# A change to a kernel

A Trainium2 kernel in Tile. Each change is traced through the code before it is run; then its result is given, and at the end why.

## The inputs

From the reference program:

~~~python
D_MODEL = 1024
BATCH = 1
SEQ = 2048
DEPTH = 1
DEC_BATCH = 1
DEC_SEQ = 32
PAST_LEN = 512
CHUNK = 64
N_GROUPS = 4
GROUP_WIDTH = D_MODEL // N_GROUPS
MIX_WIDTH = N_GROUPS * GROUP_WIDTH
CONV_WIDTH = 31
CONV_HIST = CONV_WIDTH - 1
RWKV_HEAD = 64
RWKV_HEADS = GROUP_WIDTH // RWKV_HEAD
DECAY_RANK = 32
AAA_RANK = 32
GATE_RANK = 64
POOL_WINDOWS = (2, 4, 8, 16)
POOL_GROUPS = len(POOL_WINDOWS)
POOL_CH = GROUP_WIDTH // POOL_GROUPS
POOL_HIST = max(POOL_WINDOWS) - 1
HEAD_DIM = 64
N_Q_HEADS = GROUP_WIDTH // HEAD_DIM
N_KV_HEADS = 2
GQA_GROUP = N_Q_HEADS // N_KV_HEADS
WINDOW = 128
WIN_CHUNKS = WINDOW // CHUNK
D_FF = -(-(8 * D_MODEL) // (3 * 256)) * 256
A_COLS = 2 * GROUP_WIDTH
B_COLS = 3 * GROUP_WIDTH + DECAY_RANK + AAA_RANK + GATE_RANK
C_COLS = GROUP_WIDTH
D_COLS = (N_Q_HEADS + 2 * N_KV_HEADS) * HEAD_DIM
IN_COLS = A_COLS + B_COLS + C_COLS + D_COLS
IN_SPLITS = (A_COLS, A_COLS + B_COLS, A_COLS + B_COLS + C_COLS)
RMS_EPS = 1e-6
LN_EPS = 1e-5
~~~

## The kernel

This version passes the check below. Parts that the changes do not touch are left out, as marked.

~~~python
import math
from contextlib import ExitStack
import concourse.bass as bass
import concourse.tile as tile
from concourse import mybir
from concourse.masks import make_identity
F32 = mybir.dt.float32
F32R = mybir.dt.float32r
BF16 = mybir.dt.bfloat16
AF = mybir.ActivationFunctionType
ALU = mybir.AluOpType
AX = mybir.AxisListType
PSUM = bass.MemoryType.PSUM
DRAM = bass.MemoryType.DRAM
ADD, SUB, MUL, MAX = ALU.add, ALU.subtract, ALU.mult, ALU.max
RMS_EPS = 1e-6
LN_EPS = 1e-5
GN_EPS = 64e-5
NEG = -1e30
class Seg:
    def __init__(self, name, T, PT, L, col):
        self.name, self.T, self.PT, self.L, self.col = name, T, PT, L, col
        self.NT = T // PT
        self.CPT = PT // L
        self.NC = T // L
def layer(tc, ins, outs):
    nc = tc.nc
    V, S, G, TE = nc.vector, nc.scalar, nc.gpsimd, nc.tensor
    x_p, x_s = ins["x_prompt"][0], ins["x_sample"][0]
    SEQ, D = x_p.shape
    DS = x_s.shape[0]
    KT = D // 128
# ... lines 33 to 36 left out
    DFF = w_gate.shape[1]
    NF = DFF // 128
    TB = 256
    NB = SEQ // TB
    SB = 1 if NB > 1 else 0
    ctx = ExitStack()
    XRB = 6
    PWP = 3000
    RSD = 1
    EVP = 3000
    OFF = {'R': 1000, 'Y': 1000}
    NQ = "sb"
    NT_ = ("mm",)
    PB0 = 90000
    SD = nc.scalar
    LOV = ()
    RP = ""
    YB = 1
    WHB = 3
    YT = "rk"
    KH = 8
    KI = 8
    KO = 4
    ORD = "ARnNBSOPLCYD"
    AO = "qgc,gqc".split(",")
    ORDS = "ARnNBSOPLCYD,ARPDCLOY".split(",")
    RI = 1
    CB = 2
    AUB = 2
    M = V if 1 else G
    LV0 = [[int(y) for y in x] for x in "0,13".split(",")]
    HG = 2
    NFE = 2
    FNP = 1000
    SEP = 0
    T2 = "gg,gt,ktok,btok,vtok".split(",")
    LWT = "ee"
    DLY = dict(zip("RPCLO", (int(x) for x in "10001")))
    PG = "syk"
    GB = 2
    AB = 2
    BB = 1
    TRB = 2
    ZB = 1
    R1P = "at"
    SCP = "at"
    def mm3(out, ah, al, bh, bl, first, last, more=False):
        TE.matmul(out, ah, bh, start=first, stop=False, skip_group_check=more)
        TE.matmul(out, ah, bl, start=False, stop=False, skip_group_check=more)
        TE.matmul(out, al, bh, start=False, stop=last, skip_group_check=more)
    def mm2(out, ahl, bh, bl, first, last):
        TE.matmul(out, ahl, bh, start=first, stop=False)
        TE.matmul(out, ahl, bl, start=False, stop=last)
    def add2(acc, ps):
        V.tensor_tensor(acc, acc, ps[0:DS], op=ADD)
        V.tensor_tensor(acc, acc, ps[DS:2 * DS], op=ADD)
    dpool = ctx.enter_context(tc.tile_pool(name="dram", bufs=1, space=DRAM))
    x2d = dpool.tile([SEQ + DS, D], F32, name="x2d")
    cp = ctx.enter_context(tc.tile_pool(name="cp", bufs=1))
    ident = cp.tile([128, 128], F32, name="ident")
    make_identity(getattr(nc, "_nc", nc), ident)
    nhalf = cp.tile([128, 12], F32, name="nhalf")
    G.memset(nhalf, -0.5)
    def rsqrt(out, in_, scale, eps):
        n = in_.shape[-1]
        with tc.high_priority(offset=PWP):
            (V if RSD else G).tensor_scalar(out, in_, scale, eps, op0=MUL, op1=ADD)
            G.tensor_tensor(out, out, nhalf[: in_.shape[0], :n], op=ALU.pow)
    def norm_prep(psq, sts, xts, gbc, outs=None):
        n = len(xts)
        R = max(r for _, r in xts)
# ... lines 108 to 117 left out
    def norm_tr(pst, xn, rows, hi, lo, cols):
        for g in range(KT // 4):
            ps = pst[g % len(pst)]([128, 4, 128], "xps")
            for j in range(4):
                k = 4 * g + j
                TE.transpose(ps[:, j, :rows], xn[:rows, k * 128:(k + 1) * 128], ident[:rows, :rows])
            h = hi[:, 4 * g:4 * g + 4, cols:cols + rows]
            with tc.high_priority(offset=EVP):
                S.activation(h, ps[:, :, :rows], AF.Copy)
                V.tensor_tensor(lo[:, 4 * g:4 * g + 4, cols:cols + rows], ps[:, :, :rows], h.bitcast(F32), op=SUB)
    p1 = ExitStack()
    c1 = p1.enter_context(tc.tile_pool(name="c1", bufs=1, side="left"))
    b3 = p1.enter_context(tc.tile_pool(name="b3", bufs=2, side="left"))
    p0 = ExitStack()
    pmm = p1.enter_context(tc.tile_pool(name="pmm", bufs=3, space=PSUM, side="left"))
    ppx = p1.enter_context(tc.tile_pool(name="ppx", bufs=8 - 3, space=PSUM, side="right"))
    b1 = p0.enter_context(tc.tile_pool(name="b1", bufs=1, side="right"))
    b2 = p0.enter_context(tc.tile_pool(name="b2", bufs=2, side="right"))
    b4 = p0.enter_context(tc.tile_pool(name="b4", bufs=1, side="right"))
    PSB = {"nx": 1, "rk": 2, "at": 2}
    def px(shape, name, tag="nx"):
        return ppx.tile(shape, F32, tag=tag, name=name, bufs=PSB[tag])
    def sbj(shape, name):
        return b2.tile(shape, BF16, tag="junk", name=name, bufs=1)
    PS = {"sb": sbj, "mm": lambda shape, name: pmm.tile(shape, F32, tag="mm", name=name)}
    for t_ in PSB:
        PS[t_] = lambda shape, name, t=t_: px(shape, name, t)
    gmix = cp.tile([128, D], F32, tag="gm", name="gmix")
    with tc.high_priority(offset=99000):
        nc.sync.dma_start(gmix, ins["norm_mix_g"].partition_broadcast(128).rearrange("p a d -> p (a d)"))
    rows = b2.tile([128, 2, TB], F32, tag="kt", name="rows", bufs=1)[:, 0, 0:128]
    spec = {}
    at = 0
    def vec(name, ap, n):
        nonlocal at
        SD.dma_start(rows[at:at + n], ap)
        spec[name] = (at, n)
        at += n
    def flat(name):
        t = ins[name]
        if len(t.shape) == 3:
            t = t.rearrange("o a b -> o (a b)")
        return t.rearrange("o (a p) -> (o a) p", p=128)
# ... lines 161 to 174 left out
    pv = c1.tile([128, at], F32, name="pv")
    V.tensor_copy(pv, pvp[:, :at])
    def P(name, j=0):
        a, n = spec[name]
        return pv[:, a + j:a + j + 1]
    def PR(name):
        a, n = spec[name]
        return pv[:, a:a + n]
    def derived(name, src, scale, add=0.0):
        n = spec[src][1]
        t = c1.tile([128, n], F32, name="d_" + name)
        V.tensor_scalar(t, PR(src), scale, add, op0=MUL, op1=ADD)
        return t
# ... lines 188 to 198 left out
    lw2 = c1.tile([128, 256], F32, name="lw2")
# ... lines 200 to 202 left out
    pw = c1.tile([128, 2, 128], F32, name="pw")
# ... lines 204 to 207 left out
    sinks = c1.tile([128, 4], F32, name="sinks")
    SD.dma_start(sinks, ins["attn_sinks"].partition_broadcast(128).rearrange("p a d -> p (a d)"))
    gkb = c1.tile([128, 64], F32, name="gkb")
    SD.dma_start(gkb, ins["attn_k_norm"].partition_broadcast(128).rearrange("p a d -> p (a d)"))
    bones = c1.tile([128, 128], F32, name="bones")
    M.memset(bones, 0.0)
    ind = c1.tile([128, 2, 4], F32, name="ind")
# ... lines 215 to 217 left out
        for hp in range(2):
            M.memset(ind[64 * e:64 * e + 64, hp, 2 * hp + e:2 * hp + e + 1], 1.0)
    half = c1.tile([128, 2], F32, name="half")
# ... lines 221 to 223 left out
    def tri_mask(name, blocks, L):
        t = c1.tile([blocks * L, 2 * L], F32, name=name)
        M.memset(t, 1.0)
        for c in range(blocks):
            for j, op in ((0, ALU.is_gt), (1, ALU.is_ge)):
                v = t[c * L:(c + 1) * L, j * L:(j + 1) * L]
                G.affine_select(v, v, pattern=[[1, L]], compare_op=op, fill=0.0, base=0, channel_multiplier=-1)
        return t
    amask = c1.tile([128, 4], F32, name="amask")
# ... lines 233 to 235 left out
    WINS = (2, 4, 8, 16)
    invw = c1.tile([128, 2], F32, name="invw")
    icnt = c1.tile([128, 2, 15], F32, name="icnt")
# ... lines 239 to 244 left out
    xpat = b2.tile([128, 8, 4, 8], F32, tag="t1", name="xpat", bufs=1)
# ... lines 246 to 250 left out
    xinit = c1.tile([128, 8, 32], F32, name="xinit")
# ... lines 252 to 254 left out
    for sg in (seg_p, seg_s):
        sg.mask = tri_mask("tri" + sg.name, sg.CPT, sg.L)
        n = sg.NC * (sg.L + 1)
        sg.d0 = c1.tile([128, n], F32, name="d0" + sg.name)
        M.memset(sg.d0, 1.0)
        M.memset(sg.d0.rearrange("p (a b) -> p a b", b=sg.L + 1)[:, :, 0:1], 0.0)
        sg.st = []
        for i in range(2):
            t = c1.tile([128, 2, 128], F32, name=f"st{sg.name}{i}")
            M.memset(t, 0.0)
            sg.st.append(t)
        sg.si = 0
    seg_p.z = c1.tile([128, 8, 128], F32, name="zbd")
    M.memset(seg_p.z, 0.0)
    if SEP:
        seg_s.z = c1.tile([DS, 8, DS], F32, name="zbds")
# ... lines 271 to 274 left out
    for i in range(CB):
        t = c1.tile([128, 4, 128], F32, name=f"cbd{i}")
        M.memset(t, 0.0)
        cbd.append(t)
    kt_s = c1.tile([128, 128 + DS], F32, name="kt_s")
    ck = b2.tile([128, 128], F32, tag="lnh", name="ck", bufs=1)
    SD.dma_start(ck, ins["cache_k"][0, 0].rearrange("t h d -> t (h d)"))
    vc_s = c1.tile([128, 2, 64], F32, name="vc_s")
    SD.dma_start(vc_s, ins["cache_v"][0, 0])
    ps = px([128, 128], "ckp")
# ... lines 285 to 288 left out
    sin = b2.tile([128, 2, 128], F32, tag="yo", name="sin", bufs=1)
# ... lines 290 to 293 left out
    ps = px([128, 2, 128], "sinp")
    for hp in range(2):
        TE.transpose(ps[:, hp, :], sin[:, hp, :], ident)
    V.tensor_copy(seg_s.st[0], ps)
    hist = b2.tile([32, 512], F32, tag="au", name="hist", bufs=AUB)
# ... lines 299 to 304 left out
    gb_s = c1.tile([128, 2, 30 + DS], F32, name="gb_s")
    uc_s = c1.tile([128, 2, 15 + DS], F32, name="uc_s")
    V.tensor_scalar(gb_s[:, :, 0:30], hps[:, 0, :, 0:30], 2.0, None, op0=MUL)
    V.tensor_copy(uc_s[:, :, 0:15], hps[:, 1, :, 0:15])
    carry = {s.name: c1.tile([128, 7], F32, name="carry" + s.name) for s in (seg_p, seg_s)}
    ktb = c1.tile([128, 128 + TB], F32, name="ktb")
    cuc = c1.tile([128, 2, 15], F32, name="cuc")
# ... lines 312 to 316 left out
    def load_unit(key, dma, n):
        parts = []
        if key in kept:
            while keep:
                nc.sync.dma_start(*keep.pop(0))
            for j in range(0, KT, 4):
                hl = b3.tile([128, 2, 4, 256], F32R, tag="whl", name="whl", bufs=WHB)
# ... lines 324 to 326 left out
        kept[key] = dpool.tile([KT // 4, 128, 2, 4, n], F32, name="wk_" + key)
        dv = LV0[nun[0]] if nun[0] < len(LV0) else LOV
        nun[0] += 1
        for j in range(0, KT, 4):
            hl = b3.tile([128, 2, 4, 256], F32R, tag="whl", name="whl", bufs=WHB)
            for i in range(4):
                raw = b3.tile([128, 256], F32, tag="xr", name="wraw", bufs=XRB)
# ... lines 334 to 342 left out
        return lambda k, w: (parts[k // 4][:, 0, k % 4, w], parts[k // 4][:, 1, k % 4, w])
    def load_win(c0, n):
        return load_unit(f"i{c0}", lambda r, k: nc.sync.dma_start(r[:, :n], w_in[k * 128:k * 128 + 128, c0:c0 + n]), n)
    ysx = c1.tile([128, 8, 2 * DS], F32R, name="ysx")
    ys_s = {m: (ysx[:, 2 * i:2 * i + 2, :DS], ysx[:, 2 * i:2 * i + 2, DS:]) for i, m in enumerate("abcd")}
    res_s = {}
    def yy(sg, ys):
        return ys_s if sg is seg_s else ys
    def rs(sg, res):
        return res_s if sg is seg_s else res["p"]
    def at_block(sg, b, o):
        return sg is seg_p or b == min(SB + DLY[o], NB - 1)
    def sgs(b, o):
        return [sg for sg in (seg_p, seg_s) if at_block(sg, b, o)]
    def segs(b):
        return [seg_p, seg_s] if b == SB else [seg_p]
    def norm_load(b):
        out = []
        for sg in segs(b):
            xts = []
            for i in range(sg.NT):
                xt = b1.tile([128, D], F32, tag="xt", name="xt", bufs=2)
# ... lines 365 to 367 left out
            st = b2.tile([128, 4, 2], F32, tag="xst", name="xst")
# ... lines 369 to 371 left out
    def norm(b, xn):
        xh = b1.tile([128, KT, TB + DS], F32R, tag="xh", name="xh")
        xl = b1.tile([128, KT, TB + DS], F32R, tag="xl", name="xl")
        for sg, xts in zip(segs(b), xn):
            for i, (xt, rows) in enumerate(xts):
                norm_tr([PS[x] for x in NT_], xt, rows, xh, xl, sg.col + i * 128)
        return xh, xl
    def transposed(b, xh, xl, res, c0, nm, evac):
        W = TB + DS if b == SB else TB
        wt = load_win(c0, nm * 128)
        pss = {}
        for k0 in range(0, KT, KH):
            for m in range(nm):
                if k0 == 0:
                    pss[m] = pmm.tile([128, 512], F32, tag="mm", name="pj")
# ... lines 387 to 393 left out
    def proj_b(b, xh, xl):
        res = {}
        for sg in segs(b):
            n = sg.name
            pool = b1 if sg is seg_s else b2
            rk = b1.tile([128, 4, sg.T], F32, tag="rk" + n, name="rk" + n, bufs=1)
            vv = b1.tile([128, 2, sg.T], F32, tag="vv" + n, name="vv" + n, bufs=2 if sg is seg_p else 1)
            la = b1.tile([128, 1, sg.T], F32, tag="la" + n, name="la" + n, bufs=1)
# ... lines 402 to 409 left out
        def ev_b(j0):
            def f(sg, r, m, ps):
                j = j0 + m
                u = b2.tile([128, sg.T + 1], F32, tag="u" + sg.name, name="u", bufs=2)
                cr = carry[sg.name][:, j:j + 1]
                S.activation(u[:, 1:], ps, AF.Copy)
                V.tensor_copy(u[:, 0:1], cr)
                x1 = r["rk"][:, j, :] if j < 4 else r["vv"][:, j - 4, :] if j < 6 else r["la"][:, 0, :]
                S.activation(x1, ps, AF.Copy, scale=omu[:, j:j + 1])
                V.scalar_tensor_tensor(x1, u[:, 0:sg.T], P("mu", j), x1, op0=MUL, op1=ADD)
                V.tensor_copy(cr, u[:, sg.T:sg.T + 1])
            return f
# ... lines 422 to 425 left out
    def proj(b, res, xh, xl):
        for sg in segs(b):
# ... lines 428 to 430 left out
            else:
                gb = b2.tile([128, 2, 30 + sg.T], F32, tag="gb" + n, name="gb" + n)
                uc = b2.tile([128, 2, 15 + sg.T], F32, tag="uc" + n, name="uc" + n, bufs=1)
            qkv = [b1.tile([128, 512], F32, tag="qkv", name="qkv" + n, bufs=2) for _ in range(sg.NT)]
# ... lines 435 to 444 left out
        def qkv_half(half_, c0):
            wt = load_win(c0, 256)
            pss = {}
            for k0, sg, i in ((k0, sg, i) for k0 in range(0, KT, KI) for sg in segs(b) for i in range(sg.NT)):
                if k0 == 0:
                    pss[sg.name, i] = pmm.tile([128, 512], F32, tag="mm", name="pjd")
# ... lines 451 to 457 left out
        def ev_gate(sg, r, m, ps):
            S.activation(r["gb"][:, m, 30:], ps, AF.Tanh, scale=0.5)
        def ev_val(sg, r, m, ps):
            V.scalar_tensor_tensor(r["gb"][:, m, 30:], r["gb"][:, m, 30:], 1.0, ps, op0=ADD, op1=MUL)
        def ev_c(sg, r, m, ps):
            S.activation(r["uc"][:, m, 15:], ps, AF.Copy)
            if sg is seg_p:
                V.tensor_copy(cuc[:, m], r["uc"][:, m, sg.T:])
# ... lines 466 to 475 left out
    def split_out(y, sg, yh, yl, j, src):
        h = yh[:, j, 0:sg.T]
        S.activation(h, src, AF.Copy)
        (G if "s" in PG else V).tensor_tensor(yl[:, j, 0:sg.T], src, h.bitcast(F32), op=SUB)
    def conv(sg, r, yh, yl):
        n, T = sg.name, sg.T
        gb = r["gb"]
        acc = b2.tile([128, 2, T], F32, tag="pa", name="acc" + n, bufs=3)
        for c in range(2):
            if sg is seg_s:
                for t in range(0, T, 16):
                    pr = b2.tile([128, 16, 31], F32, tag="pa", name="cpr", bufs=3)
# ... lines 488 to 496 left out
        flat = b2.tile([128, 512], F32, tag="lnh", name="lnh" + n, bufs=1)
        hh = flat[:, 0:2 * T].rearrange("p (c t) -> p c t", c=2)
        yn = flat.rearrange("p (i c) -> p i c", i=2)
        th = b2.tile([128, 2, T], F32, tag="pa", name="lnt" + n, bufs=3)
        PT, NT = sg.PT, sg.NT
        pa = px([128, NT, 256], "lna")
        st = b2.tile([128, 4, NT], F32, tag="lnst", name="lnst")
        bn = b2.tile([128, NT, 6], F32, tag="lnbn", name="lnbn")
# ... lines 505 to 520 left out
        V.scalar_tensor_tensor(hh, th, 1.0, hh, op0=ADD, op1=MUL)
        for c in range(2):
            split_out(None, sg, yh, yl, c, hh[:, c, :])
    def pool(sg, r, yh, yl, first):
        n, T = sg.name, sg.T
        uc = r["uc"]
        N = T + 15
        s1 = b2.tile([128, 2, N], F32, tag="pa", name="s1" + n, bufs=3)
        s2 = b2.tile([128, 2, N], F32, tag="pa", name="s2" + n, bufs=3)
        d = b2.tile([128, 2, T], F32, tag="pa", name="pd" + n, bufs=3)
# ... lines 531 to 540 left out
        ps = px([128, 2, T], "pps")
# ... lines 542 to 546 left out
    def attn_prep(sg, b, r):
        PT, NT = sg.PT, sg.NT
        samp = sg is seg_s
        st = b4.tile([128, 2, NT, 6], F32, tag="ast" + sg.name, name="ast", bufs=1)
        qns = []
        for i in range(NT):
            qkv = r["qkv"][i]
            qn = b4.tile([128, 8, 64], F32, tag="aqn", name="aqn", bufs=2)
            S.activation(qn[:PT, 0:6, :].rearrange("p h d -> p (h d)"), qkv[:PT, 0:384], AF.Square)
            V.tensor_reduce(st[:PT, 0, i, :], qn[:PT, 0:6, :], axis=AX.X, op=ADD)
            qns.append(qn)
        rsqrt(st[:PT, 1].rearrange("p i h -> p (i h)"), st[:PT, 0].rearrange("p i h -> p (i h)"), 1.0 / 64, RMS_EPS)
        vts = []
        for i, qn in enumerate(qns):
# ... lines 561 to 567 left out
            if last:
                ko = b4.tile([128, 2, 64], F32, tag="aqt", name="ko", bufs=1)
# ... lines 570 to 573 left out
            if not samp:
                vt = b4.tile([128, 128], F32, tag="avt", name="avt", bufs=3)
                S.activation(vt, qkv[:, 384:512], AF.Copy)
                vts.append(vt)
        r.update(qns=qns, vts=vts)
    def attn(sg, b, i, r, yh, yl):
        n, PT = sg.name, sg.PT
# ... lines 581 to 583 left out
        st = b4.tile([128, 12], F32, tag="ast2", name="ast2", bufs=1)
        tp = px([128, 3, 128], "atp", "at")
        for g in range(2):
            TE.transpose(tp[:, g, :PT], qn[:PT, 2 * g:2 * g + 2, :].rearrange("p h d -> p (h d)"), ident[:PT, :PT])
        TE.transpose(tp[:, 2, :PT], qn[:PT, 4:6, :].rearrange("p h d -> p (h d)"), ident[:PT, :PT])
        qt = b4.tile([128, 2, 128], F32, tag="aqt", name="aqt", bufs=1)
        S.activation(qt[:, :, :PT], tp[:, 0:2, :PT], AF.Copy, scale=gq8[:, 0:1])
        if samp:
            ktr, k0, c0, NK = kt_s, 128, 0, 128 + PT
        else:
            if i == 0:
                if gi:
                    S.activation(ktb[:, 0:128], ktb[:, TB:TB + 128], AF.Copy)
            ktr, k0 = ktb, 128 + i * 128
            c0 = k0 - 128 if gi else k0
            NK = k0 + 128 - c0
        V.tensor_scalar(ktr[:, k0:k0 + PT], tp[:, 2, :PT], P("gk"), None, op0=MUL)
        pr = b4.tile([128, 4, 256], F32, tag="apr", name="apr", bufs=1)
        for kv in range(2):
            sp = px([128, 2, 256], "asp", "at")
            o = slice(64 * kv, 64 * kv + 64)
            for g in range(2):
                TE.matmul(sp[:PT, g, :NK], qt[o, g, :PT], ktr[o, c0:c0 + NK], start=True, stop=True)
            if samp:
                V.tensor_copy(pr[:PT, 2 * kv:2 * kv + 2, :NK], sp[:PT, :, :NK])
            else:
                V.tensor_tensor(pr[:PT, 2 * kv:2 * kv + 2, :NK].rearrange("p g (a k) -> p g a k", k=64),
                                sp[:PT, :, :NK].rearrange("p g (a k) -> p g a k", k=64),
                                amask[:, 4 - NK // 64:].unsqueeze(1).unsqueeze(3).to_broadcast([128, 2, NK // 64, 64]), op=ADD)
        V.tensor_reduce(st[:PT, 0:4], pr[:PT, :, :NK], axis=AX.X, op=MAX)
        V.tensor_tensor(st[:PT, 0:4], st[:PT, 0:4], sinks[:PT], op=MAX)
        V.tensor_tensor(st[:PT, 4:8], sinks[:PT], st[:PT, 0:4], op=SUB)
        V.tensor_scalar(st[:PT, 0:4], st[:PT, 0:4], -1.0, None, op0=MUL)
        sm = b4.tile([128, 8], F32, tag="asm", name="asm", bufs=1)
        S.activation(sm[:PT, 4:8], st[:PT, 4:8], AF.Exp)
        for h in range(4):
            S.activation(pr[:PT, h, :NK], pr[:PT, h, :NK], AF.Exp, bias=st[:PT, h:h + 1], accum_out=sm[:PT, h:h + 1])
        V.tensor_tensor(st[:PT, 8:12], sm[:PT, 0:4], sm[:PT, 4:8], op=ADD)
        V.reciprocal(st[:PT, 8:12], st[:PT, 8:12])
        for h in range(4):
            S.activation(pr[:PT, h, :NK], pr[:PT, h, :NK], AF.Copy, scale=st[:PT, 8 + h:9 + h])
        if samp:
            vcur = qkv
            parts = [(0, 128, lambda kv: vc_s[:, kv, :]), (128, PT, lambda kv: vcur[:PT, 384 + 64 * kv:448 + 64 * kv])]
        else:
            vt = r["vts"][i]
            parts = [(NK - 128, 128, lambda kv: vt[:, 64 * kv:64 * kv + 64])]
            if NK == 256:
                vp = vprev[0]
                parts = [(0, 128, lambda kv: vp[:, 64 * kv:64 * kv + 64])] + parts
            vprev[0] = vt
        ot = px([128, 2, 128], "aot", "at")
        for kv in range(2):
            tpp = px([128, 2, 2, 128], "aptp", "at")
            pt = b4.tile([128, 2, 2, 128], F32, tag="apt", name="apt", bufs=1)
            for j, (k0, kn, vf) in enumerate(parts):
                for g in range(2):
                    TE.transpose(tpp[:kn, j, g, :PT], pr[:PT, 2 * kv + g, k0:k0 + kn], ident[:PT, :PT])
                S.activation(pt[:kn, j, :, :PT], tpp[:kn, j, :, :PT], AF.Copy)
            for j, (k0, kn, vf) in enumerate(parts):
                TE.matmul(ot[64 * kv:64 * kv + 64, :, :PT], vf(kv), pt[:kn, j, :, :PT], start=j == 0, stop=j == len(parts) - 1)
        cs = slice(i * 128, i * 128 + PT)
        h = yh[:, :, cs]
        S.activation(h, ot[:, :, :PT], AF.Copy)
        V.tensor_tensor(yl[:, :, cs], ot[:, :, :PT], h.bitcast(F32), op=SUB)
    def rtile(sg, shape, tag, bufs=1):
        if sg is seg_s and SEP and tag in ("ar", "bt", "kt", "tr", "kr", "gate", "bonus", "yo"):
            tag, bufs = tag + "s", 1
        return b2.tile(shape, F32, tag=tag, name=tag + sg.name, bufs=bufs)
    def rwkv_prep(sg, r):
        n, T, L, NC, PT = sg.name, sg.T, sg.L, sg.NC, sg.PT
        rk, vv, la = r["rk"], r["vv"], r["la"][:, 0, :]
        def tl(shape, tag, bufs=1):
            return rtile(sg, shape, tag, bufs)
        lat = la
        S.activation(lat[0:32], la[0:32], AF.Tanh)
        S.activation(lat[64:128], la[64:128], AF.Tanh, scale=0.5)
        V.tensor_scalar(lat[64:128], lat[64:128], 0.5, 0.5, op0=MUL, op1=ADD)
        lw = tl([128, 2, NC, L + 1], LWT)
        G.memset(lw[:, :, :, 0:1], 0.0)
        tw, ta, gate = tl([128, 2, T], "t1"), tl([128, 2, T], "t3"), tl([128, 2, T], "gate", GB)
        for nm, o in (("pw", slice(0, 32)), ("pa", slice(32, 64)), ("pg", slice(64, 128))):
            ps = px([128, 2, T], nm, R1P)
            for hp in range(2):
                TE.matmul(ps[:, hp, :], lw2[o, hp * 128:hp * 128 + 128], lat[o], start=True, stop=True)
            if nm == "pg":
                S.activation(gate, ps, AF.Copy)
                continue
            for hp in range(2):
                S.activation((tw if nm == "pw" else ta)[:, hp, :], ps[:, hp, :], AF.Tanh, scale=0.5,
                             bias=(hw0 if nm == "pw" else ha0)[:, hp:hp + 1])
        e2 = 0.5 * math.exp(-0.5)
        V.tensor_scalar(lw[:, :, :, 1:], tw.rearrange("p a (c l) -> p a c l", l=L), -e2, -e2, op0=MUL, op1=ADD)
        cb = tl([128, 2, NC, L + 1], "t2")
        for hp in range(2):
# ... lines 679 to 686 left out
        S.activation(ex, cmv, AF.Exp)
        S.activation(ei, cmv, AF.Exp, scale=-1.0)
        sq = tl([128, 2, T], "t2")
        kmod = tl([128, 2, T], "t4")
        ar = tl([128, 2, 2, T], "ar", AB)
        bt = tl([128, 2, T], "bt", BB)
        kt = tl([128, 2, T], "kt", BB)
        def ch(t):
            return t.rearrange("p (c l) -> p c l", l=L)
        for hp in range(2):
            k = rk[:, 2 + hp, :]
            S.activation(sq[:, hp, :], k, AF.Square, scale=P("kk", hp))
            V.tensor_scalar(kmod[:, hp, :], ta[:, hp, :], hka[:, hp:hp + 1], omka[:, hp:hp + 1], op0=MUL, op1=ADD)
            V.scalar_tensor_tensor(ch(ar[:, hp, 0, :]), ch(k), nkk[:, hp:hp + 1], ex[:, hp, :, 0:L], op0=MUL, op1=MUL)
            V.scalar_tensor_tensor(ta[:, hp, :], ta[:, hp, :], 1.0, k, op0=ADD, op1=MUL)
            V.scalar_tensor_tensor(ch(bt[:, hp, :]), ch(ta[:, hp, :]), hkk[:, hp:hp + 1], ei[:, hp, :, 1:], op0=MUL, op1=MUL)
            V.tensor_tensor(ch(ar[:, hp, 1, :]), ch(rk[:, hp, :]), ex[:, hp, :, 1:], op=MUL)
        (G if "k" in PG else V).tensor_tensor(kmod, kmod, rk[:, 2:4, :], op=MUL)
        for hp in range(2):
            (G if "t" in PG else V).tensor_tensor(ch(kt[:, hp, :]), ch(kmod[:, hp, :]), ei[:, hp, :, 1:], op=MUL)
            V.scalar_tensor_tensor(kmod[:, hp, :], rk[:, hp, :], P("rk", hp), kmod[:, hp, :], op0=MUL, op1=MUL)
        pbn = px([128, 2, T], "pbn", R1P)
        for hp in range(2):
            TE.matmul(pbn[:, hp, :], bones, kmod[:, hp, :], start=True, stop=True)
        bonus = tl([128, 2, T], "bonus", GB)
        V.tensor_tensor(bonus, pbn, vv, op=MUL)
# ... lines 713 to 717 left out
        V.tensor_copy(dd[:, :, NC - 1:NC], ex[:, :, NC - 1:NC, L])
        pn = px([128, sg.NT, 4], "pn", R1P)
        for i in range(sg.NT):
            for hp in range(2):
# ... lines 722 to 729 left out
        for i in range(sg.NT):
# ... lines 731 to 741 left out
            for e in range(2):
                for hp in range(2):
                    V.scalar_tensor_tensor(tr[:PT, 2 * hp + e, :], sc[e][:PT, hp, 0, :], n2[:PT, i, 2 * hp + e:2 * hp + e + 1],
                                           sg.mask, op0=MUL, op1=MUL)
                V.tensor_tensor(kr[:PT, :, e, :], sc[e][:PT, :, 1, :], sg.mask.unsqueeze(1).to_broadcast([PT, 2, 2 * L]), op=MUL)
            tds = td[:PT, 4 * i:4 * i + 4, :]
            if L == 64:
                V.tensor_scalar(tds, tr[:PT, :, 0:32], half[:PT, 0:1], None, op0=MUL)
                V.scalar_tensor_tensor(tds, tr[:PT, :, 32:64], half[:PT, 1:2], tds, op0=MUL, op1=ADD)
            else:
                V.tensor_copy(tds, tr[:PT, :, 0:32])
            trs.append(tr)
            krs.append(kr)
        tp = tl([128, 32, 32], "ee")
        V.transpose(tp[:PT].rearrange("p a b -> p (a b)"),
# ... lines 757 to 771 left out
        for q in range(PT // 32):
            pq = slice(32 * q, 32 * q + 32)
            V.transpose(z[pq, :, 32 * q:32 * q + 32].rearrange("p q (r m) -> p r m q", m=4), xx[pq].rearrange("p a b -> p (a b)"))
        r.update(ar=ar, bt=bt, kt=kt, trs=trs, krs=krs, z=z, n2=n2, dd=dd, e0=e0, gate=gate, bonus=bonus)
    def rwkv(sg, b, r, last):
        n, T, L, NC, PT = sg.name, sg.T, sg.L, sg.NC, sg.PT
        ar, bt, kt, trs, krs, z, n2, dd, e0, gate, bonus, vv = (r[k] for k in (
            "ar", "bt", "kt", "trs", "krs", "z", "n2", "dd", "e0", "gate", "bonus", "vv"))
        def tl(shape, tag, bufs=1):
            return rtile(sg, shape, tag, bufs)
        sc_ = sg.st[sg.si]
        s0 = sg.st[1 - sg.si]
        for hp in range(2):
            V.tensor_scalar(s0[:, hp, :], sc_[:, hp, :], e0[:, hp:hp + 1], None, op0=MUL)
        sg.si = 1 - sg.si
        yo = tl([128, 2, T], "yo")
        yns = []
        vs = [None] * sg.NT
        def scan(i):
            tr, kr, kk_, bk_, vt, gg, gt = vs[i]
            wp = px([128, 2, 128], "wp", "rk")
            ww = tl([128, 4, 64], "ww")
            yp = px([128, 2, 128], "yp", "rk")
            for c in range(sg.CPT):
                g = i * sg.CPT + c
                o = slice(c * L, (c + 1) * L)
                s0 = sg.st[sg.si]
                s1 = sg.st[1 - sg.si]
                sg.si = 1 - sg.si
                sd = tl([128, 2, 128], "sd")
                for hp in range(2):
                    TE.matmul(wp[o, hp, :], gt[:, hp, o], s0[:, hp, :], start=True, stop=True)
                    S.activation(sd[:, hp, :], s0[:, hp, :], AF.Copy, scale=dd[:, hp, g:g + 1])
                V.tensor_tensor(ww[o], wp[o].rearrange("p a (e v) -> p (a e) v", v=64), gg[o, 1], op=ADD)
                pp_ = px([128, 2, 64], "pp", "rk")
                for hp in range(2):
                    for src, rhs, st, sp in ((bk_, ww, True, False), (kk_, vt, False, True)):
                        for e in range(2):
                            TE.matmul(pp_[64 * e:64 * e + 64, hp, :], src[o, 2 * hp + e, :], rhs[o, 2 * hp + e, :], start=st, stop=sp)
                for hp in range(2):
                    for e in range(2):
                        q = slice(64 * e, 64 * e + 64)
                        V.scalar_tensor_tensor(s1[q, hp, q], pp_[q, hp, :], dd[q, hp, g:g + 1], sd[q, hp, q], op0=MUL, op1=ADD)
                for hp in range(2):
                    TE.matmul(yp[o, hp, :], ar[:, hp, 1, g * L:(g + 1) * L], s0[:, hp, :], start=True, stop=False)
                    for e in range(2):
                        h = 2 * hp + e
                        w = slice(64 * e, 64 * e + 64)
                        TE.matmul(yp[o, hp, w], tr[o, h, L:2 * L], ww[o, h, :], start=False, stop=False)
                        TE.matmul(yp[o, hp, w], kr[o, hp, e, L:2 * L], vt[o, h, :], start=False, stop=e == 1)
            st = tl([128, 4, 8], "gst", 2)
            rs = tl([128, 8], "grs", 2)
            yn = tl([128, 4, 64], "gyn", 2)
            yv = yp[:PT].rearrange("p a (e v) -> p (a e) v", v=64)
            for h in range(4):
                V.bn_stats(st[:PT, h, 0:6], yv[:, h, :])
                V.bn_aggr(st[:PT, h, 6:8], st[:PT, h, 0:6])
            rsqrt(rs[:PT, 0:4], st[:PT, :, 7], 1.0, GN_EPS)
            V.scalar_tensor_tensor(rs[:PT, 4:8], st[:PT, :, 6], -1.0, rs[:PT, 0:4], op0=MUL, op1=MUL)
            for h in range(4):
                S.activation(yn[:PT, h, :], yv[:, h, :], AF.Identity, scale=rs[:PT, h:h + 1], bias=rs[:PT, 4 + h:5 + h])
            yns.append(yn)
        def local(i):
            tok = slice(i * PT, (i + 1) * PT)
            tr, kr = trs[i], krs[i]
            ta_ = px([128, 2, 256], "tka", "rk")
            for hp in range(2):
                w = slice(128 * hp, 128 * hp + 128)
                TE.transpose(ta_[:PT, 0, w], ar[:, hp, 0, tok], ident)
                TE.transpose(ta_[:PT, 1, w], kt[:, hp, tok], ident)
            au = tl([128, 2, 4, 64], "au", AUB)
            S.activation(au[:PT, 0], ta_[:PT, 0, :].rearrange("p (h k) -> p h k", k=64), AF.Copy)
            kk_ = tl([128, 4, 64], "ktok", 1 + ("ktok" in T2))
            S.activation(kk_[:PT], ta_[:PT, 1, :].rearrange("p (h k) -> p h k", k=64), AF.Copy)
            yield
            tb_ = px([128, 2, 256], "tkb", "rk")
            for hp in range(2):
                w = slice(128 * hp, 128 * hp + 128)
                TE.transpose(tb_[:PT, 0, w], bt[:, hp, tok], ident)
                TE.transpose(tb_[:PT, 1, w], vv[:, hp, tok], ident)
            bk_ = tl([128, 4, 64], "btok", 1 + ("btok" in T2))
            V.tensor_tensor(bk_[:PT], tb_[:PT, 0, :].rearrange("p (h k) -> p h k", k=64),
                            n2[:PT, i, :].unsqueeze(2).to_broadcast([PT, 4, 64]), op=MUL)
            vt = tl([128, 4, 64], "vtok", 1 + ("vtok" in T2))
            S.activation(vt[:PT], tb_[:PT, 1, :].rearrange("p (h k) -> p h k", k=64), AF.Copy)
            yield
            up = px([128, 4, 64], "up", "rk")
            for h in range(4):
                for c in range(sg.CPT):
                    o = slice(c * L, (c + 1) * L)
                    TE.matmul(up[o, h, :], kr[o, h // 2, h % 2, 0:L], vt[o, h, :], start=True, stop=True)
            S.activation(au[:PT, 1], up[:PT], AF.Copy)
            yield
            gp = px([128, 2, 4, 64], "gp", "rk")
            for h in range(4):
                TE.matmul(gp[:PT, :, h, :], z[:PT, 4 * i + h, :PT], au[:PT, :, h, :], start=True, stop=True)
            gg = tl([128, 2, 4, 64], "gg", 1 + ("gg" in T2))
            S.activation(gg[:PT], gp[:PT], AF.Copy)
            yield
            if L == 64:
                cq = cbd[i % len(cbd)]
                for c in range(2):
                    o = 64 * c
                    V.tensor_copy(cq[o:o + 32, :, o + 32:o + 64], tr[o:o + 32, :, 32:64])
                cp_ = px([128, 2, 4, 64], "cgp", "rk")
                for h in range(4):
                    TE.matmul(cp_[:, :, h, :], cq[:, h, :], gg[:, :, h, :], start=True, stop=True)
                S.activation(au, cp_, AF.Copy)
                yield
                g2 = px([128, 2, 4, 64], "g2p", "rk")
                for h in range(4):
                    TE.matmul(g2[:, :, h, :], z[:, 4 * i + h, :], au[:, :, h, :], start=True, stop=True)
                V.tensor_tensor(gg, gg, g2, op=ADD)
                yield
            gt = au[:, 0].rearrange("p (a e) v -> p a (e v)", a=2)
            gtp = px([128, 2, 128], "gtp", "rk")
            for hp in range(2):
                TE.transpose(gtp[:, hp, :PT], gg[:PT, 0, 2 * hp:2 * hp + 2, :].rearrange("p a b -> p (a b)"), ident[:PT, :PT])
            S.activation(gt[:, :, :PT], gtp[:, :, :PT], AF.Copy)
            vs[i] = tr, kr, kk_, bk_, vt, gg, gt
        for tiles in ([range(sg.NT)] if RI else [[i] for i in range(sg.NT)]):
            steps = [local(i) for i in tiles]
# ... lines 894 to 897 left out
        if last:
            fin = sg.st[sg.si]
            so, sh = (rwkv_s, shift_s) if sg is seg_s else (rwkv_p, shift_p)
            fp = px([128, 2, 128], "fp", "rk")
            for hp in range(2):
                TE.transpose(fp[:, hp, :], fin[:, hp, :], ident)
            fs = tl([128, 2, 128], "sd")
            V.tensor_copy(fs, fp)
# ... lines 906 to 908 left out
            state_out(carry[n], 7, 1.0, sh[0].rearrange("o (a p) -> (o a) p", p=128))
        return yns, gate, bonus, yo
    def rwkv_out(sg, yns, gate, bonus, yo, yh, yl):
        PT = sg.PT
        for i, yn in enumerate(yns):
            yt = px([128, 2, 128], "yt", YT)
            for hp in range(2):
                TE.transpose(yt[:, hp, :PT], yn[:PT, 2 * hp:2 * hp + 2, :].rearrange("p a b -> p (a b)"), ident[:PT, :PT])
            for hp in range(2):
                S.activation(yo[:, hp, i * PT:(i + 1) * PT], yt[:, hp, :PT], AF.Identity, scale=P("gng", hp), bias=P("gnb", hp))
        (G if "y" in PG else V).tensor_tensor(yo, yo, bonus, op=ADD)
        (G if "y" in PG else V).tensor_tensor(yo, yo, gate, op=MUL)
        for hp in range(2):
            split_out(None, sg, yh, yl, hp, yo[:, hp, :])
    def state_out(src, m, scale, dst):
        ps = px([128, 128], "sto")
        TE.transpose(ps[:m, :], src, ident)
        t = b3.tile([32, 128], F32, tag="sto", name="sto", bufs=1)
        V.tensor_scalar(t[:m], ps[:m], scale, None, op0=MUL)
        nc.sync.dma_start(dst, t[:m])
    def y_tiles():
        ys = {}
        for m in "abcd":
            yh = b3.tile([128, 2, TB], F32R, tag="yh" + m, name="yh" + m, bufs=YB if m == "b" else 1)
            yl = b3.tile([128, 2, TB], F32R, tag="yl" + m, name="yl" + m, bufs=YB if m == "b" else 1)
            ys[m] = (yh, yl)
        return ys
    def is_last(sg, b):
        return sg is seg_s or b == NB - 1
    def mix_b(b, res, ys):
        with tc.high_priority(offset=int(RP)) if RP else ExitStack():
            outs_ = []
            for sg in sgs(b, "R"):
                if outs_:
                    mix_y(outs_, ys)
                    if not SEP:
                        rwkv_prep(sg, rs(sg, res))
                outs_ = [(sg, rwkv(sg, b, rs(sg, res), is_last(sg, b)))]
        return outs_
    def mix_y(outs_, ys):
        for sg, o in outs_:
            rwkv_out(sg, *o, *yy(sg, ys)["b"])
    def mix_p(b, res):
        for sg in sgs(b, "P"):
            r = rs(sg, res)
            attn_prep(sg, b, r)
            if is_last(sg, b):
                co, po = (conv_s, pool_s) if sg is seg_s else (conv_p, pool_p)
                for c in range(2):
                    w = slice(c * 128, c * 128 + 128)
                    state_out(r["gb"][:, c, sg.T:sg.T + 30], 30, 0.5, co[0, 0][:, w])
                    state_out(r["uc"][:, c, sg.T:sg.T + 15], 15, 1.0, po[0, 0][:, w])
    def mix_d(b, res, ys):
        for sg in sgs(b, "P"):
            for i in range(sg.NT):
                attn(sg, b, i, rs(sg, res), *yy(sg, ys)["d"])
    def mix_a(b, res, ys):
        for sg in sgs(b, "C"):
            conv(sg, rs(sg, res), *yy(sg, ys)["a"])
    def mix_c(b, res, ys):
        for sg in sgs(b, "L"):
            r = rs(sg, res)
            pool(sg, r, *yy(sg, ys)["c"], sg is seg_p and b == 0)
    def out_proj(b, ys):
        for q in range(D // 256):
            cw = slice(q * 256, q * 256 + 256)
            def dma(raw, k):
                if k < 6:
                    nc.sync.dma_start(raw, w_out[k * 128:k * 128 + 128, cw])
                    return
                for kv in range(2):
                    r = 768 + 128 * kv + 64 * (k - 6)
                    nc.sync.dma_start(raw[64 * kv:64 * kv + 64], w_out[r:r + 64, cw])
            wt = load_unit(f"o{q}", dma, 256)
            pss = {}
            for k0, sg, i in ((k0, sg, i) for k0 in range(0, KT, KO) for sg in sgs(b, "O") for i in range(sg.NT)):
                PT = sg.PT
                if k0 == 0:
                    src = x_s if sg is seg_s else x_p[b * TB + i * 128:b * TB + i * 128 + 128]
                    xr = b3.tile([128, 256], F32, tag="xr", name="xr", bufs=XRB)
                    nc.sync.dma_start(xr[:PT], src[:, cw])
                    pss[sg.name, i] = pmm.tile([128, 512], F32, tag="mm", name="po"), xr
# ... lines 991 to 1010 left out
        for sg in sgs(0, "R") if SEP else [seg_p]:
# ... lines 1012 to 1045 left out
    TT, NP = SEQ + DS, NF // 2
    WN = 10
    act_d = dpool.tile([NF, 128, TT], F32, name="act_d")
    NB2, XSB = 3, 2
    HM = -(-TT // (16 * NB2)) * 8
    FB = [(r, min(2 * HM, TT - r)) for r in range(0, TT, 2 * HM)]
    p2 = ExitStack()
    def pool2(name, side, to=p2):
        return to.enter_context(tc.tile_pool(name="p2" + name, reuse_waits="tile", bufs=1, side=side))
# ... lines 1055 to 1057 left out
    gcol = cp.tile([128, KT], F32, name="gcol")
    nc.sync.dma_start(gcol, ins["norm_ffn_g"].rearrange("o (k p) -> p (o k)", p=128))
    def ffn_x(r0, n, bank):
        xT = fx.tile([128, 2 * NF * 128], F32, tag="xT", name="xT")[:, :KT * 2 * HM].rearrange("p (k t) -> p k t", k=KT)
        for c in range(0, n, 128):
            m = min(128, n - c)
            xs = fx.tile([128, D], F32, tag="xs", name="xs", bufs=XSB)
            st = fx.tile([128, 4], F32, tag="xst", name="xst", bufs=2)
            junk = fx.tile([128, D], BF16, tag="fjunk", name="fjunk")
# ... lines 1067 to 1077 left out
        H = n // 2
        q = {"b11": xT[:, 0:4, 0:H], "b21": xT[:, 4:8, 0:H], "b12": xT[:, 0:4, H:2 * H], "b22": xT[:, 4:8, H:2 * H]}
        ft = fx.tile([128, 3, 4, HM], F32, tag="ft", name="ft")
        for j, nm in enumerate(("t1", "t2", "t4")):
# ... lines 1082 to 1088 left out
    XOPS = ("b11", "t2", "t3", "t1", "b21", "t4", "b22")
    WOPS = ("a11", "s2", "s3", "s1", "a12", "a22", "s4")
    def ffn_ops(q, H):
        o = {}
        for nm in XOPS:
            hi = fo.tile([128, 4, HM], F32R, tag="h" + nm, name="xh")
            lo = fo.tile([128, 4, HM], F32R, tag="l" + nm, name="xl")
            for k in (slice(0, 2), slice(2, 4)):
                S.activation(hi[:, k, :H], q[nm][:, k], AF.Copy)
                V.tensor_tensor(lo[:, k, :H], q[nm][:, k], hi[:, k, :H].bitcast(F32), op=SUB)
            o[nm] = hi, lo
        return o
    def ffn_w(wsrc, g):
        q = {}
        for nm, kh, fc in (("a11", 0, 0), ("a21", 0, 1), ("a22", 1, 1), ("a12", 1, 0)):
            q[nm] = fr.tile([128, 4, 128], F32, tag="wf", name="wf", bufs=WN)
            c = (2 * g + fc) * 128
            nc.sync.dma_start(q[nm], wsrc[kh * 512:kh * 512 + 512, c:c + 128].rearrange("(k p) c -> p k c", p=128))
        for nm in ("s1", "s2", "s4"):
            q[nm] = fr.tile([128, 4, 128], F32, tag="wf", name="wf", bufs=WN)
# ... lines 1109 to 1114 left out
        for nm in WOPS:
            hi = fw.tile([128, 4, 128], F32R, tag="wh", name="wh", bufs=WN)
            lo = fw.tile([128, 4, 128], F32R, tag="wl", name="wl", bufs=WN - 1)
# ... lines 1118 to 1121 left out
    def products(wo, xo, H):
        def prod(ps, i, first):
            (wh, wl), (xh, xl) = wo[WOPS[i]], xo[XOPS[i]]
            for k in range(4):
                mm3(ps[:, :H], wh[:, k, :], wl[:, k, :], xh[:, k, :H], xl[:, k, :H], first and k == 0, k == 3, not first)
        def ps():
            return pgu.tile([128, 512], F32, tag="gu", name="gu")
        def tmp(tag):
            return fs.tile([128, HM], F32, tag=tag, name=tag, bufs=2)
# ... lines 1131 to 1148 left out
    def ffn_pair(r0, n, g, xo, H):
        sil = {}
        at = {fc: fs.tile([128, 2 * HM], F32, tag="act", name="act", bufs=3) for fc in (0, 1)}
        for wsrc in (w_gate, w_up):
            a, u2, c22, c, e = products(ffn_w(wsrc, g), xo, H)
            with tc.high_priority(offset=EVP):
# ... lines 1155 to 1167 left out
                for fc, ps in ((1, c), (0, e)):
                    u = fs.tile([128, HM], F32, tag="u4", name="u4", bufs=2)
# ... lines 1170 to 1175 left out
    def bank0():
        banks[0] += 1
        return px([128, 4, 128], "xps", ("at", "rk")[banks[0] % 2])
# ... lines 1179 to 1182 left out
    pgu = p2.enter_context(tc.tile_pool(name="pgu", reuse_waits="tile", bufs=7, space=PSUM, side="right"))
    pnr = p2.enter_context(tc.tile_pool(name="pnr", reuse_waits="tile", bufs=1, space=PSUM, side="left"))
    for i, (r0, n) in enumerate(FB):
        H = n // 2
# ... lines 1187 to 1189 left out
        for g in range(NP):
            if g == NP - 2 and i + 1 < len(FB):
                with tc.high_priority(offset=FNP):
                    xT = ffn_x(*FB[i + 1], lambda: pnr.tile([128, 4, 128], F32, tag="nr", name="xps"))
# ... lines 1194 to 1196 left out
    HB = 5
    d1 = p3.enter_context(tc.tile_pool(name="d1", reuse_waits="tile", bufs=1, side="left"))
    d2 = p3.enter_context(tc.tile_pool(name="d2", reuse_waits="tile", bufs=1, side="right"))
    pdn = p3.enter_context(tc.tile_pool(name="pdn", reuse_waits="tile", bufs=4, space=PSUM, side="left"))
    def down_w(f, w):
        raw = d1.tile([128, 512], F32, tag="draw", name="draw", bufs=4)
        nc.sync.dma_start(raw, w_down[f * 128:(f + 1) * 128, w])
        hl = d1.tile([128, 2, 512], F32R, tag="dw", name="dw", bufs=NF + HB)
        S.activation(hl[:, 0], raw, AF.Copy)
        (G if f % 5 in (1, 3) else V).tensor_tensor(hl[:, 1], raw, hl[:, 0].bitcast(F32), op=SUB)
        return hl[:, 0], hl[:, 1]
    for hf in range(D // 512):
# ... lines 1209 to 1211 left out
        for t in range(TT // 128 + 1):
            n = min(128, TT - t * 128)
            e = t % 2
            af = d2.tile([128, NF, 128], F32, tag="af", name="af") if e else fx.tile(
                [128, 3 * 4 * HM], F32, tag="ft", name="af")[:, :NF * 128].rearrange("p (f t) -> p f t", f=NF)
            nc.sync.dma_start(af[:, :, :n], act_d[:, :, t * 128:t * 128 + n].rearrange("f p c -> p f c"))
            hl = (d2 if e else fx).tile([128, 2 * NF * 128], F32R, tag="ahl" if e else "xT", name="ah")
# ... lines 1219 to 1224 left out
            xr = d2.tile([128, 512], F32, tag="xr", name="xr", bufs=2)
            nc.sync.dma_start(xr[:n], x2d[t * 128:t * 128 + n, w])
            ps = pdn.tile([128, 512], F32, tag="ps", name="dn")
# ... lines 1228 to 1241 left out
_INS = ['x_prompt', 'x_sample', 'cache_conv', 'state_rwkv', 'state_rwkv_shift', 'cache_pool', 'cache_k', 'cache_v',
# ... lines 1243 to 1245 left out
def out_shapes(inputs):
    xp, xs = inputs['x_prompt'].shape, inputs['x_sample'].shape
    res = [xp, xs]
    for s in ((1, 1, 30, 256), (1, 1, 4, 64, 64), (1, 1, 896), (1, 1, 15, 256), (1, 1, 128, 2, 64), (1, 1, 128, 2, 64)):
        res += [s, s]
    return res
def kernel(**inputs):
# ... lines 1253 to 1259 left out
    for name in _INS:
        a = _np.ascontiguousarray(inputs[name])
        arrays[f"in_{name}_dram"] = a
        ins[name] = nc.dram_tensor(f"in_{name}_dram", a.shape, _mybir.dt.from_np(a.dtype), kind="ExternalInput").ap()
    shapes = out_shapes(inputs)
    for i, shape in enumerate(shapes):
        outs.append(nc.dram_tensor(f"out_{i}_dram", shape, F32, kind="ExternalOutput").ap())
# ... lines 1267 to 1271 left out
~~~

## The check

Each version is built for the chip and then run in the instruction-level simulator with its race detector on. The run must end, and the outputs must be finite and agree with the reference within bounds. A version can fail by a data race, a semaphore race, a deadlock, NaN or inf, wrong values, a read of memory that it has not written, or a refusal by the build. The simulator fills memory that was never written with NaN and refuses most reads of bytes that still belong to an earlier tile. Tile gives a tile its slot at its first write; tiles of one tag take their slots in the order in which the code first writes them, while other ready work may be reordered; a deadlock over slots is found when the kernel is built. The race detector takes semaphore waits and drains, with what follows from them, as order. Queue order serves between TensorE's matmuls and transposes, except in the row-tile case below; on another engine it does not order a compute instruction's write after an earlier compute instruction's read, whatever the distance. It also counts as data races, when nothing orders them, two engines on one PSUM bank and 32-partition quadrant, reads included; two matmuls from different row tiles of one tiling mode into one bank and quadrant; and two Pool instructions in which different Q7 cores both read or both write the same 16 partitions, the cores being counted from each operand's start partition. A wait on an engine's compute instruction covers its earlier compute instructions. Most reads of SBUF or PSUM bytes last written under another tensor's name are refused, padding included.

## Change 1, to the kernel above

~~~diff
--- before.py
+++ after.py
@@ -40,7 +40,7 @@
     NB = SEQ // TB
     SB = 1 if NB > 1 else 0
     ctx = ExitStack()
-    XRB = 6
+    XRB = 4
     PWP = 3000
     RSD = 1
     EVP = 3000
@@ -599,11 +599,13 @@
             NK = k0 + 128 - c0
         V.tensor_scalar(ktr[:, k0:k0 + PT], tp[:, 2, :PT], P("gk"), None, op0=MUL)
         pr = b4.tile([128, 4, 256], F32, tag="apr", name="apr", bufs=1)
+        sps = [px([128, 2, 256], "asp", "at") for _ in range(2)]
+        for g in range(2):
+            for kv in range(2):
+                o = slice(64 * kv, 64 * kv + 64)
+                TE.matmul(sps[kv][:PT, g, :NK], qt[o, g, :PT], ktr[o, c0:c0 + NK], start=True, stop=True)
         for kv in range(2):
-            sp = px([128, 2, 256], "asp", "at")
-            o = slice(64 * kv, 64 * kv + 64)
-            for g in range(2):
-                TE.matmul(sp[:PT, g, :NK], qt[o, g, :PT], ktr[o, c0:c0 + NK], start=True, stop=True)
+            sp = sps[kv]
             if samp:
                 V.tensor_copy(pr[:PT, 2 * kv:2 * kv + 2, :NK], sp[:PT, :, :NK])
             else:
@@ -632,16 +634,19 @@
                 vp = vprev[0]
                 parts = [(0, 128, lambda kv: vp[:, 64 * kv:64 * kv + 64])] + parts
             vprev[0] = vt
-        ot = px([128, 2, 128], "aot", "at")
+        pts = []
         for kv in range(2):
             tpp = px([128, 2, 2, 128], "aptp", "at")
-            pt = b4.tile([128, 2, 2, 128], F32, tag="apt", name="apt", bufs=1)
+            pt = b4.tile([128, 2, 2, 128], F32, tag="apt", name="apt", bufs=2)
+            pts.append(pt)
             for j, (k0, kn, vf) in enumerate(parts):
                 for g in range(2):
                     TE.transpose(tpp[:kn, j, g, :PT], pr[:PT, 2 * kv + g, k0:k0 + kn], ident[:PT, :PT])
                 S.activation(pt[:kn, j, :, :PT], tpp[:kn, j, :, :PT], AF.Copy)
-            for j, (k0, kn, vf) in enumerate(parts):
-                TE.matmul(ot[64 * kv:64 * kv + 64, :, :PT], vf(kv), pt[:kn, j, :, :PT], start=j == 0, stop=j == len(parts) - 1)
+        ot = px([128, 2, 128], "aot", "at")
+        for j, (k0, kn, vf) in enumerate(parts):
+            for kv in range(2):
+                TE.matmul(ot[64 * kv:64 * kv + 64, :, :PT], vf(kv), pts[kv][:kn, j, :, :PT], start=j == 0, stop=j == len(parts) - 1)
         cs = slice(i * 128, i * 128 + PT)
         h = yh[:, :, cs]
         S.activation(h, ot[:, :, :PT], AF.Copy)
@@ -662,10 +667,12 @@
         lw = tl([128, 2, NC, L + 1], LWT)
         G.memset(lw[:, :, :, 0:1], 0.0)
         tw, ta, gate = tl([128, 2, T], "t1"), tl([128, 2, T], "t3"), tl([128, 2, T], "gate", GB)
-        for nm, o in (("pw", slice(0, 32)), ("pa", slice(32, 64)), ("pg", slice(64, 128))):
-            ps = px([128, 2, T], nm, R1P)
-            for hp in range(2):
+        low = {nm: (px([128, 2, T], nm, t), o) for nm, t, o in (
+            ("pw", R1P, slice(0, 32)), ("pa", R1P, slice(32, 64)), ("pg", "nx", slice(64, 128)))}
+        for hp in range(2):
+            for ps, o in low.values():
                 TE.matmul(ps[:, hp, :], lw2[o, hp * 128:hp * 128 + 128], lat[o], start=True, stop=True)
+        for nm, (ps, o) in low.items():
             if nm == "pg":
                 S.activation(gate, ps, AF.Copy)
                 continue
@@ -812,6 +819,16 @@
                     for e in range(2):
                         q = slice(64 * e, 64 * e + 64)
                         V.scalar_tensor_tensor(s1[q, hp, q], pp_[q, hp, :], dd[q, hp, g:g + 1], sd[q, hp, q], op0=MUL, op1=ADD)
+                if sg.CPT == 2:
+                    for hp in range(2):
+                        TE.matmul(yp[64 * hp:64 * hp + 64, c, :], ar[:, hp, 1, g * L:(g + 1) * L], s0[:, hp, :], start=True, stop=False)
+                    for x, y, q in ((kr, vt, 1), (tr, ww, 0)):
+                        for e in range(2):
+                            for hp in range(2):
+                                h = 2 * hp + e
+                                lhs = x[o, hp, e, L:2 * L] if q else x[o, h, L:2 * L]
+                                TE.matmul(yp[64 * hp:64 * hp + 64, c, 64 * e:64 * e + 64], lhs, y[o, h, :], start=False, stop=not q and e == 1)
+                    continue
                 for hp in range(2):
                     TE.matmul(yp[o, hp, :], ar[:, hp, 1, g * L:(g + 1) * L], s0[:, hp, :], start=True, stop=False)
                     for e in range(2):
@@ -912,6 +929,13 @@
         PT = sg.PT
         for i, yn in enumerate(yns):
             yt = px([128, 2, 128], "yt", YT)
+            if sg.CPT == 2:
+                for c in range(2):
+                    TE.transpose(yt[:, c, :], yn[:, 2 * c:2 * c + 2, :].rearrange("p a b -> p (a b)"), ident)
+                for hp in range(2):
+                    S.activation(yo[:, hp, i * PT:(i + 1) * PT].rearrange("p (c l) -> p c l", c=2), yt[:, :, 64 * hp:64 * hp + 64],
+                                 AF.Identity, scale=P("gng", hp), bias=P("gnb", hp))
+                continue
             for hp in range(2):
                 TE.transpose(yt[:, hp, :PT], yn[:PT, 2 * hp:2 * hp + 2, :].rearrange("p a b -> p (a b)"), ident[:PT, :PT])
             for hp in range(2):
~~~

### Trace

1. Hunks in order.
- `XRB` 6 to 4: slots of tag "xr" in `b3` (`wraw`, `xr`).
- Score matmuls in `attn`: both "at" tiles `sps` are written before evacuation, in g-outer order.
- `pt` (tag "apt") goes to `bufs=2`; `ot` is allocated after both `tpp`; the PV matmuls interleave over `kv`.
- `rwkv_prep`: `pw`, `pa` on "at", `pg` on "nx"; the matmuls run hp-outer.
- `scan`, `CPT == 2`: `yp` gets partition = (hp, token in chunk), column = (c, e, v).
- `rwkv_out`, `CPT == 2`: matching transposes and activations.

2. Are four "xr" slots enough? In `out_proj`, each `xr` is loaded at `k0 == 0` and held until its store after the residual add. `TB = 256` gives `NT = 2` for the prompt (the `i * 128` offsets), and the sample adds one at block `min(SB + 1, NB - 1) = 2`, so at most 3 are live. `load_unit` is called before that loop, so on a key's first use its 8 `wraw` tiles come earlier in the tag's order, and the `xr` tiles wait on conversions of `wraw`; for a key in `kept` it makes no `wraw` tiles, and the `xr` tiles follow the earlier unit's `xr` tiles. The next unit's tiles of the tag follow in order and have at least one slot at once, more after the stores that follow the adds. The conversion lines 334 to 342 and the add in 991 to 1010 are left out. On the printed lines, 3 is within 4.

3. Space. Tag "xr" frees 2 × 256 × 4 = 2048 bytes per partition on the left side. `apt` is 2·2·128·4 = 2048 bytes, and the second slot adds 2048 on the right. The net change is zero. `PSB` is unchanged at 1 + 2 + 2 = 5 banks, matching `bufs=8 - 3`.

4. Do the score tiles deadlock on "at" (2 slots)? Order of first writes: `tp`, `sps[0]`, `sps[1]`. `sps[0]` takes the second slot. `sps[1]` needs `tp` released, whose readers are the `qt` activation and `V.tensor_scalar(ktr[...], tp[:, 2, :PT], ...)`. Both are inputs of the score matmuls and wait on no score tile, so the slot comes free.

5. Row-tile conflict in the scores? `o = slice(0, 64)` and `slice(64, 128)` are different row tiles. Issue order is (g0,kv0), (g0,kv1), (g1,kv0), (g1,kv1). kv0 always writes `sps[0]`, kv1 always `sps[1]`: two live tiles, each 2·256·4 = 2048 bytes, one bank each. Within a bank both matmuls share a row tile. Each is `start=True, stop=True`; the Trainium skill, "PSUM — Partial Sum Buffer", states that a start flag clears written-bits and not data, over the whole bank but only in the quadrants written. So g0's columns survive g1.

6. PV section. Tag order: `tpp` (kv0), `tpp` (kv1), `ot`. The two `tpp` reuse the `sps` slots, released after the copies into `pr`. `ot` waits for the first `tpp`, released by `S.activation(pt[...], tpp[...])`, which needs an "apt" slot. Both `pt` tiles are now live until the last matmuls, and `bufs=2` supplies exactly two. The previous call's `pt` tiles are released by matmuls that precede this call in the code.

7. Interleaved accumulation into `ot`, with `NK == 256`: j0 kv0 starts on partitions 0–63; j0 kv1 starts on 64–127, clearing quadrants 2 and 3 only; j1 kv0 finds its bits in quadrants 0 and 1 still set and adds; j1 kv1 likewise. First tile (`gi` false): one part, both flags. Sample: part 1 has K = 32 from partition 0 for both kv, so no second row tile appears. The lambdas `vf(kv)` take `kv` as argument and close over `vt`, `vp`, `vcur`, fixed in this call.

8. `rwkv_prep`. Three row ranges (0–32, 32–64, 64–128) write three tiles, hence three banks; each is 2·256·4 = 2048 bytes. First writes: `pw`, `pa`, `pg`. Two "at" slots are needed together, then the single "nx" slot. Earlier holders of either tag have readers earlier in the code, none depending on these matmuls; the schedule in lines 1012 to 1045 is left out. The later `pbn` on "at" needs `pw` released by its Tanh activations, which do not depend on `pbn`. The second loop reads each `ps` after both hp writes, since the whole matmul loop precedes it.

9. New `yp` groups. `CPT == 2` matches `L == 64`, `PT = 128`; the sample takes the old path. Trip c = 0, `o` = 0:64: hp0 starts on partitions 0–63, columns 0–127 (lhsT [128, 64], rhs `s0[:, hp, :]` [128, 128]); hp1 starts on 64–127, other quadrants. Eight accumulating matmuls follow, each K = 64, output [64, 64], on columns whose bits the start set. Trip c = 1 starts on columns 128–255 and clears the bank's bits; c = 0's group is already issued in full and matmuls complete in program order. Stop flags: per hp half the last matmul is (tr, e = 1), and `not q and e == 1` is true there for both hp. Every (hp, c) region is written, so all of `yp` is defined before `bn_stats`. `sp`, `st` and `q` are rebound but reassigned before later use.

10. Row tiles in `yp`? Trip 0's small matmuls use rows 0–63, trip 1's rows 64–127, and now both land in the same bank and quadrants, which the old layout kept apart by `yp[o, ...]`. An order is required. Trip 1's `yp` matmuls come after its `pp_` matmuls, and those with `tr` read `ww[o]` of trip 1. "rk" has 2 slots for `wp`, `yp` and `pp_`; the printed order `wp`, `pp_`, `yp` fills both, so trip 1's `pp_` needs a third. That disagrees with `"rk": 2` unless `wp` is released, and `wp` is written again in trip 1 and read by the `ww` add, after which trip 0's `pp_` slot is also long free: `yp` took it, and trip 1's `pp_` takes `wp`'s. The count resolves. For the order: trip 1's `wp` matmul reads trip 0's `s1`. It follows trip 0's `yp` matmuls in the code; if issued so, the `ww` add waits on it, which covers earlier TensorE work, and `pp_` waits on `ww`. Trip 1's small `yp` matmuls follow `pp_` in code. The K = 128 start matmul between them uses another tiling mode. This chain rests on issue in code order, which readiness favours: trip 0's `yp` matmuls need only `ww` and the slot freed by the `s1` updates. A residual risk stays.

11. Values. `yv` index (a e) now means (c, e), partition (hp, l). Statistics are per partition and per 64 columns, so each is still one token and one head. `yn[:, 2c:2c+2]` transposed gives `yt[(e v), c, (hp l)]`. `yt[:, :, 64*hp:64*hp+64]` is [(e v), c, l], and `yo[:, hp, tile]` split as (c l) matches it; `gng`, `gnb` per (e v) and hp apply as before. Heads: `h = 2*hp + e` for `tr`, `vt`, `ww`; `kr[o, hp, e]` as in the old lines.

12. Slots, space, flags and layout all close. The riskiest new access is the pair of row tiles writing one quadrant of `yp`; it should be ordered through `V.tensor_tensor(ww[o], wp[o]..., gg[o, 1], op=ADD)`. A race there is possible, not certain. The version is expected to pass.

Verdict before the run: it passes the check (chance of passing: 66 in 100).

### Result

The version failed with a data race.

~~~text
PsumBankConflict: PSUM bank conflict (core 0): PE WRITE(yp_1473) and the earlier PE WRITE(yp_1473) both use PSUM bank 7, partitions 0-31, and nothing orders them: the earlier instruction is PE instruction #476 and engine PE is only synchronized with PE instructions through #458. PSUM collision: two Tensor Engine matmuls from different row tiles (stationary operands at SBUF partitions 0 and 64, tiling mode 64x64) write the same PSUM bank quadrant (partitions 0-63 and 0-63) without ordering. The PE array runs different row tiles of one tiling mode concurrently; on trn2 this is NRT error 1004 (PSUM_COLLISION) at 4 or more fp32 columns per matmul and silently wrong sums at 1-2 columns.
Prior Instruction I-1501 :  PE Matmult out=[dt.float32@yp_1473_set+64:[[256, 64], [1, 64]]] in=[dt.float32@wwp_1472_set+64:[[256, 64], [1, 64]], dt.float32@trp_796_set+192:[[512, 64], [1, 64]]] start_tensor_calc=False stop_tensor_calc=True tile_size=(64, 64) tile_position=(0, 0) 
Current Instruction I-1524 :  PE Matmult out=[dt.float32@yp_1473_set+128:[[256, 64], [1, 64]]] in=[dt.float32@vtokp_1390_set+16384:[[256, 64], [1, 64]], dt.float32@krp_797_set+32832:[[512, 64], [1, 64]]] start_tensor_calc=False stop_tensor_calc=False tile_size=(64, 64) tile_position=(64, 0) 
~~~

## Trying a fix

Step 10 named this risk. PE #476 is trip 0's `tr` matmul (hp 0, e 1) and the current one is trip 1's first `kr` matmul; PE synchronization reaches only #458. A repair must put another engine's read of chunk 0 between them; `bn_stats` can be it.

~~~diff
--- before.py
+++ after.py
@@ -800,4 +800,5 @@
             ww = tl([128, 4, 64], "ww")
             yp = px([128, 2, 128], "yp", "rk")
+            gs = tl([128, 4, 8], "gst", 2)
             for c in range(sg.CPT):
                 g = i * sg.CPT + c
@@ -829,4 +830,6 @@
                                 lhs = x[o, hp, e, L:2 * L] if q else x[o, h, L:2 * L]
                                 TE.matmul(yp[64 * hp:64 * hp + 64, c, 64 * e:64 * e + 64], lhs, y[o, h, :], start=False, stop=not q and e == 1)
+                    for e in range(2):
+                        V.bn_stats(gs[:, 2 * c + e, 0:6], yp[:, c, 64 * e:64 * e + 64])
                     continue
                 for hp in range(2):
@@ -837,10 +840,11 @@
                         TE.matmul(yp[o, hp, w], tr[o, h, L:2 * L], ww[o, h, :], start=False, stop=False)
                         TE.matmul(yp[o, hp, w], kr[o, hp, e, L:2 * L], vt[o, h, :], start=False, stop=e == 1)
-            st = tl([128, 4, 8], "gst", 2)
+            st = gs
             rs = tl([128, 8], "grs", 2)
             yn = tl([128, 4, 64], "gyn", 2)
             yv = yp[:PT].rearrange("p a (e v) -> p (a e) v", v=64)
             for h in range(4):
-                V.bn_stats(st[:PT, h, 0:6], yv[:, h, :])
+                if sg.CPT == 1:
+                    V.bn_stats(st[:PT, h, 0:6], yv[:, h, :])
                 V.bn_aggr(st[:PT, h, 6:8], st[:PT, h, 0:6])
             rsqrt(rs[:PT, 0:4], st[:PT, :, 7], 1.0, GN_EPS)
~~~

Chunk 0's statistics wait for its last `yp` matmuls on all partitions. Tile serializes two engines on one bank, so trip 1's start matmuls wait for those reads, whatever order readiness gives. No PSUM or SBUF slot is added, and the `gst` tile has its own name because `st` is rebound in the loop. The reads need nothing from trip 1, so no slot cycle should arise. The remaining risk is a later fault that the first one hid. Chance of passing: 86 in 100.

The patched version passed the check.

The pass confirms that the pair is now ordered and that this order builds without a deadlock over slots; the patched version was not run on a chip. The patch cures the fault: chunk 1's `yp` matmuls wait for Vector reads, which wait for chunk 0's. Its price is that chunk 1's `yp` matmuls now wait for chunk 0's two `V.bn_stats`, which used to stand after both chunks; it keeps the new `yp` layout. The sentence that a repair "must" put another engine's read between the pair was too strong: keeping the two row tiles in different banks or quadrants, as the old layout did with quadrants, would also meet the rule. No printed line shows another place to mend, and no run tested the other hunks alone.

## Why change 1 failed

Writes from different row tiles of one tiling mode need synchronisation within one bank and quadrant; queue order does not give it. The message and the Trainium skill, "PSUM — Partial Sum Buffer", both state this. The kernel before the change wrote `yp[o, hp, w]`, which kept each row tile in its own quadrants. The skill reports error 1004 for such pairs. Whether the K = 128 start matmuls in between would separate this pair on a chip was not run.

The trace in hindsight. Step 10 found the place and closed it wrongly: "Trip 1's small `yp` matmuls follow `pp_` in code." That sentence is true of the code, but it is not a wait. The step took code order for issue order, called that something "readiness favours", and step 12 adopted the `ww` add as the ordering line. Of the small `yp` matmuls, only those with `tr` read `ww`. The printed loop `for x, y, q in ((kr, vt, 1), (tr, ww, 0))` puts the `kr` matmuls first, and these read `kr`, finished in `rwkv_prep`, and `vt`, finished in `local`; their start matmul adds `ar`, finished in `rwkv_prep`, and chunk 0's `s1`. Listing these inputs would have shown no dependency on chunk 1's half of `ww`, on chunk 1's `pp_`, or on any instruction that waits for all of chunk 0's `yp` matmuls. Readiness can even favour them over `pp_`, which has to wait for chunk 1's `wp` matmuls and the add. Nor does readiness put trip 0's `yp` matmuls ahead of trip 1's `wp`: by step 10's own slot count both wait on the `s1` updates. With no forced wait, the forecast should have been a failure by a data race. The patched version supplies that wait through chunk 0's `bn_stats`, and it passed.

To carry over. When a PSUM layout change makes matmuls from different row tiles of one tiling mode write one bank and quadrant, take the first matmul of the later row tile and look for a wait that covers the earlier ones, among its own dependencies or those of an instruction that must be issued before it. A waiting neighbour that merely precedes it in the code is not such an order.
